# A change to a kernel

A Trainium2 kernel in raw Bass for eight cores. Each change is traced through the code before it is run; then its result is given, and at the end why.

## The inputs

From the reference program:

~~~python
D_MODEL = 2048
BATCH = 32
SEQ = 256
DEPTH = 2
DEC_BATCH = 2
DEC_SEQ = 1024
GRID_W = 64
D_MIX = D_MODEL
D_A = D_MIX // 2
D_B = D_MIX // 4
D_C = D_MIX - D_A - D_B
LRU_BLOCKS = 8
LRU_BW = D_A // LRU_BLOCKS
LRU_C = 8.0
CONV_A_W = 4
FNET_GROUPS = 4
FNET_GW = D_B // FNET_GROUPS
CONV_C_W = 31
D_IN = 2 * D_A + D_B + 2 * D_C
D_FF = ((8 * D_MODEL + 3 * 256 - 1) // (3 * 256)) * 256
N_MOD = 6
EPS = 1e-6
def setup_inputs(seed: int = 0) -> dict:
    key = jax.random.key(seed)
    ks = jax.random.split(key, 32)
    f32 = jnp.float32
    def nrm(k, shape, scale):
        return jax.random.normal(k, shape, f32) * scale
    a0 = jax.random.uniform(ks[12], (DEPTH, 2, D_A), f32, minval=0.9, maxval=0.999)
    return {
        "x_prompt": nrm(ks[0], (BATCH, SEQ, D_MODEL), 1.0),
        "x_sample": nrm(ks[1], (DEC_BATCH, DEC_SEQ, D_MODEL), 1.0),
        "c": nrm(ks[2], (DEC_BATCH, D_MODEL), 1.0),
        "state_lru": nrm(ks[3], (DEC_BATCH, DEPTH, 2, D_A), 1.0),
        "c_ctx": nrm(ks[4], (D_MODEL,), 1.0),
        "w_mod": nrm(ks[5], (DEPTH, D_MODEL, N_MOD * D_MODEL), 0.5 * D_MODEL ** -0.5),
        "b_mod": nrm(ks[6], (DEPTH, N_MOD * D_MODEL), 0.02),
        "norm_mix": 1.0 + nrm(ks[7], (DEPTH, D_MODEL), 0.02),
        "norm_ffn": 1.0 + nrm(ks[8], (DEPTH, D_MODEL), 0.02),
        "w_in": nrm(ks[9], (DEPTH, D_MODEL, D_IN), D_MODEL ** -0.5),
        "conv_a_w": nrm(ks[10], (DEPTH, CONV_A_W, D_A), CONV_A_W ** -0.5),
        "conv_a_b": nrm(ks[11], (DEPTH, D_A), 0.02),
        "lru_wa": nrm(ks[13], (DEPTH, 2, LRU_BLOCKS, LRU_BW, LRU_BW), LRU_BW ** -0.5),
        "lru_ba": nrm(ks[14], (DEPTH, 2, D_A), 0.02),
        "lru_wx": nrm(ks[15], (DEPTH, 2, LRU_BLOCKS, LRU_BW, LRU_BW), LRU_BW ** -0.5),
        "lru_bx": nrm(ks[16], (DEPTH, 2, D_A), 0.02),
        "lru_lam": jnp.log(a0) - jnp.log1p(-a0),
        "conv_c_w": nrm(ks[17], (DEPTH, CONV_C_W, D_C), CONV_C_W ** -0.5),
        "conv_c_b": nrm(ks[18], (DEPTH, D_C), 0.02),
        "ln_c_g": 1.0 + nrm(ks[19], (DEPTH, D_C), 0.02),
        "ln_c_b": nrm(ks[20], (DEPTH, D_C), 0.02),
        "out_norm": 1.0 + nrm(ks[21], (DEPTH, D_MIX), 0.02),
        "w_out": nrm(ks[22], (DEPTH, D_MIX, D_MODEL), D_MIX ** -0.5),
        "w_gu": nrm(ks[23], (DEPTH, D_MODEL, 2 * D_FF), D_MODEL ** -0.5),
        "w_down": nrm(ks[24], (DEPTH, D_FF, D_MODEL), D_FF ** -0.5),
        "final_norm": 1.0 + nrm(ks[25], (D_MODEL,), 0.02),
    }
~~~

## The kernel

This version passes the check below. Parts that the changes do not touch are left out, as marked.

~~~python
import math
from contextlib import ExitStack
import numpy as np
import concourse.bass as bass
import concourse.mybir as mybir
from concourse.bass_utils import run_bass_kernel_spmd
F32 = mybir.dt.float32
BF16 = mybir.dt.bfloat16
AF = mybir.ActivationFunctionType
ALU = mybir.AluOpType
D = 2048
NT = 1280
SEG = 256
NSEG = 5
L = 2
D_A, D_B, D_C = 1024, 512, 512
D_IN = 3584
D_FF = 5632
NHT = D_FF // 128
EPS = 1e-6
CH = [(0, 512), (512, 512), (1024, 256)]
CHSEG = [(0, 2), (2, 2), (4, 1)]
CJ = [0, 0, 1]
BLK = 4096
XW, MW = 21790, 10240
FTO = [0, 1, 2, 3, 4, 5, 6, 7, 8, 9, 13, 14, 15, 10, 11, 12]
PV_LAYER = [("nm", 16), ("nf", 16), ("caw", 32), ("cab", 8), ("ba", 16), ("bx", 16), ("lam", 16),
            ("ccb", 4), ("lng", 4), ("lnb", 4), ("on", 16), ("bmod", 96)]
PV_OFF = {}
# ... lines 30 to 36 left out
NPV = _o
HEAD = 3
COLS = {"out1": 3072, "inB": 2048, "dgC": 31 * 128}
# ... lines 40 to 57 left out
def ffn_nk(q):
    return 8 if q < 5 else 4
def ffn_order(q):
    ts = [q * 8 + tl for tl in range(ffn_nk(q))]
    if q == 0:
        return [(t, c) for c in range(3) for t in ts[:HEAD]] + [(t, c) for t in ts[HEAD:] for c in range(3)]
    return [(t, c) for t in ts for c in range(3)]
FFN_ALL = [tc for q in range(6) for tc in ffn_order(q)]
def plan():
    ev = []
    def use(b, few):
        ev.append((b, True, few))
        ev.append((b, False, few))
# ... lines 71 to 112 left out
def slots(ev):
    ends = {b: i for i, (b, begins, few) in enumerate(ev) if not begins}
    free = [-1] * 5
    out = {}
    for i, (b, begins, few) in enumerate(ev):
        if begins:
            s = min(range(3 if few else 5), key=lambda j: (free[j], j))
            assert free[s] < i
            free[s] = ends[b]
            out[b] = s
    return out
def ffn_of(b):
    if b[0] == "mod":
        return 0 if b[1] or b[2] >= 40 else None
    return b[1] if b[0] in ("gu", "down", "down5") else None
class Sig:
    def __init__(self, sem, counts):
        self.sem, self.counts, self.n, self.known = sem, counts, 0, bool(counts)
    def inc(self, *key, by=1):
        self.n += by
        self.counts[key] = self.n
        return self.sem, by
    def at(self, *key):
        return self.sem, self.counts[key] if self.known else self.counts.get(key, 1)
SIGNALS = [
    "pv", "cv", "h0", "mk", "dsm", "id", "post", *("xin%d" % i for i in range(16)), *("w%d" % i for i in range(5)),
    "lw0", "lw1", "yout", "xst",
    "init", "scv", "mod", "modv", "amod", "lrup", "lrupd", "scth", "xpos",
    "sq", "cs", "rsq", "rec", "dgr", "bc", "rst", "nmt", "hb", "hbv",
    "xa", "xpad", "ph", "conv", "xcb", "gate", "th", "ex", "as2", "sqr", "ya", "gel", "u", "fix", "scan", "st",
    "hsum", "mA",
    "inb", "xbt", "y", "ycp", "p1", "mB",
    "incv", "tg", "glu", "vph", "cc", "vc", "vcb", "vs", "lnm", "lnq", "lnv", "ln", "mC",
    "msc", "op", "tp", "xup",
    "gu", "sil", "actb", "dn", "fin",
]
class Signals:
    def __init__(self, nc, es, counts):
        self.of = {n: Sig(es.enter_context(nc.semaphore("s_" + n)), counts.setdefault(n, {})) for n in SIGNALS}
    def __getitem__(self, n):
        return self.of[n]
def build_once(counts):
    nc = bass.Bass("TRN2", target_bir_lowering=False)
    events = plan()
    blocks = [b for b, begins, _ in events if begins]
    slot_of = slots(events)
    main = {b: i for i, b in enumerate(b for b in blocks if b[0] != "P")}
    nmain = len(main)
    dr = {}
    dr["xT"] = nc.dram_tensor("xT", [128, 16, NT], F32, kind="ExternalInput").ap()
    dr["post"] = nc.dram_tensor("post", [128, 640], F32, kind="ExternalInput").ap()
    dr["cv"] = nc.dram_tensor("cv", [128, 32], F32, kind="ExternalInput").ap()
    dr["h0"] = nc.dram_tensor("h0", [128, L * 2 * 8 * NSEG], F32, kind="ExternalInput").ap()
    dr["mask"] = nc.dram_tensor("mask", [128, 4], F32, kind="ExternalInput").ap()
    dr["pv"] = nc.dram_tensor("pv", [128, NPV], F32, kind="ExternalInput").ap()
    dr["ws"] = nc.dram_tensor("ws", [nmain, 128, BLK], F32, kind="ExternalInput").ap()
    dr["pstr"] = nc.dram_tensor("pstr", [4, 128, BLK], F32, kind="ExternalInput").ap()
    dr["id"] = nc.dram_tensor("id", [128, 128], F32, kind="ExternalInput").ap()
    dr["dsm"] = nc.dram_tensor("dsm", [128, 1280], F32, kind="ExternalInput").ap()
    dr["lruw"] = nc.dram_tensor("lruw", [L * 8, 128, 512], F32, kind="ExternalInput").ap()
    dr["yT"] = nc.dram_tensor("yT", [128, 16, NT], F32, kind="ExternalOutput").ap()
    dr["st"] = nc.dram_tensor("st", [128, L * 2 * 8 * NSEG], F32, kind="ExternalOutput").ap()
    dr["xs"] = nc.dram_tensor("xs", [128, 16, NT], F32).ap()
    with ExitStack() as es:
        def sb(name, shape, dt):
            return es.enter_context(nc.sbuf_tensor("sb_" + name, shape, dt))
# ... lines 179 to 192 left out
        cst = sb("cst", [128, 4], F32)
# ... lines 194 to 197 left out
        rstd = sb("rstd", [128, NT], F32)
# ... lines 199 to 201 left out
        ps = es.enter_context(nc.psum_tensor("ps", [128, 8, 512], F32))
        S = Signals(nc, es, counts)
        block = es.enter_context(nc.Block())
        def f32(reg, off, *shape):
            ap = reg[:, off:off + int(np.prod(shape))]
            return ap.rearrange("p (a b) -> p a b", a=shape[0], b=shape[1]) if len(shape) == 2 else ap
        def b16(reg, off, *shape):
            n = int(np.prod(shape))
            ap = reg[:, off:off + n // 2].bitcast(BF16)[:, 0:n]
            if len(shape) == 2:
                ap = ap.rearrange("p (a b) -> p a b", a=shape[0], b=shape[1])
            if len(shape) == 3:
                ap = ap.rearrange("p (a b c) -> p a b c", a=shape[0], b=shape[1], c=shape[2])
            return ap
# ... lines 216 to 236 left out
        MG = {"A": mA, "B": mB, "C": mC}
        GROUPS = {"A": (8, 0), "B": (4, 8), "C": (4, 12)}
        actb = b16(mr, 0, 8, NT)
        th = f32(mr, 5120, 2, 512)
        tmps = [f32(mr, 5120, 512), f32(mr, 5632, 512), rstd[:, 0:512], rstd[:, 512:1024]]
        dg = f32(xr, 20480, 512)
        def pvc(name, l, col):
            return pv[:, PV_OFF[(name, l)] + col:PV_OFF[(name, l)] + col + 1]
        def pvs(name, l, n):
            return pv[:, PV_OFF[(name, l)]:PV_OFF[(name, l)] + n]
        def modc(l, i, kt, j):
            return modv[:, l, i * 16 + kt, j:j + 1]
        def wblk(b, k):
            s, n = slot_of[b], COLS.get(b[0], BLK)
            ap = wr[:, s, 0:n] if s < 3 else b16(mr, 6144 + 2048 * (s - 3), BLK)[:, 0:n]
            return ap.rearrange("p (k n) -> p k n", k=k, n=n // k)
        def landed(b):
            return S["w%d" % slot_of[b]].at(*b)
# ... lines 255 to 277 left out
        bank_of = {}
        @block.sync
        def _(sp):
            sp.dma_start(out=cvt[:], in_=dr["cv"]).then_inc(*S["cv"].inc(by=16))
            sp.dma_start(out=pv[:], in_=dr["pv"]).then_inc(*S["pv"].inc(by=16))
            sp.dma_start(out=post, in_=dr["post"]).then_inc(*S["post"].inc(by=16))
            for kt in range(16):
                sp.dma_start(out=x[:, kt, :], in_=dr["xT"][:, kt, :]).then_inc(*S["xin%d" % kt].inc(0, by=16))
            sp.dma_start(out=h0t[:], in_=dr["h0"]).then_inc(*S["h0"].inc(by=16))
            sp.dma_start(out=maskt[:], in_=dr["mask"]).then_inc(*S["mk"].inc(by=16))
            for l in range(L):
                src = dr["xT"] if l == 0 else dr["xs"]
                sp.wait_ge(*S["mA"].at(l, 7))
                if l:
                    sp.wait_ge(*S["xst"].at(15, 2))
                for kt in (0, 1, 2, 3, 5, 6, 7, 8, 9):
                    sp.dma_start(out=x[:, kt, :], in_=src[:, kt, :]).then_inc(*S["xin%d" % kt].inc(1 + l, by=16))
                sp.wait_ge(*S["cs"].at(("A", l), 7))
                sp.dma_start(out=x[:, 4, :], in_=src[:, 4, :]).then_inc(*S["xin4"].inc(1 + l, by=16))
                sp.wait_ge(*S["glu"].at(l, 3, 2))
                for kt in (13, 14, 15):
                    sp.dma_start(out=x[:, kt, :], in_=src[:, kt, :]).then_inc(*S["xin%d" % kt].inc(1 + l, by=16))
                sp.wait_ge(*S["mC"].at(l, 1))
                for kt in (10, 11, 12):
                    sp.dma_start(out=x[:, kt, :], in_=src[:, kt, :]).then_inc(*S["xin%d" % kt].inc(1 + l, by=16))
                for c, (t0, W) in enumerate(CH):
                    for kt in range(16):
                        if l == 0:
                            sp.wait_ge(*S["xup"].at(0, "down5", c, kt))
                            sp.dma_start(out=dr["xs"][:, kt, t0:t0 + W],
                                         in_=x[:, kt, t0:t0 + W]).then_inc(*S["xst"].inc(kt, c, by=16))
                        else:
                            sp.wait_ge(*S["fin"].at(kt, c))
                            sp.dma_start(out=dr["yT"][:, kt, t0:t0 + W],
                                         in_=x[:, kt, t0:t0 + W]).then_inc(*S["yout"].inc(kt, c, by=16))
            sp.wait_ge(*S["st"].at(L - 1, 7, 1))
            sp.dma_start(out=dr["st"], in_=stout[:]).then_inc(*S["yout"].inc("st", by=16))
            sp.wait_ge(*S["yout"].at("st"))
        @block.gpsimd
        def _(pool):
            held, inm = {}, set()
            pool.dma_start(out=ident[:], in_=dr["id"]).then_inc(*S["id"].inc(by=16))
            pool.dma_start(out=dsm[:], in_=dr["dsm"]).then_inc(*S["dsm"].inc(by=16))
            for b in blocks:
                if b[0] == "inA":
                    l, n = b[1], b[2]
                    if l or n >= 2:
                        pn = 8 * l + n - 2
                        pool.wait_ge(*S["gate"].at(pn // 8, pn % 8, 5, 1))
                    pool.dma_start(out=lruwb[:, n % 2, :],
                                   in_=dr["lruw"][l * 8 + n]).then_inc(*S["lw%d" % (n % 2)].inc(l, n, by=16))
                s, n = slot_of[b], COLS.get(b[0], BLK)
                if s in held:
                    pool.wait_ge(*consumed(held[s]))
                if s >= 3 and ffn_of(b) is not None and (s, ffn_of(b)) not in inm:
                    inm.add((s, ffn_of(b)))
                    pool.wait_ge(*S["tp"].at(ffn_of(b), "outC", 2, 15))
                held[s] = b
                src = dr["pstr"][b[2]] if b[0] == "P" else dr["ws"][main[b]]
                pool.dma_start(out=wblk(b, n // 128 if n % 512 else 8),
                               in_=src[:, 0:n].rearrange("p (a b) -> p a b", a=n // 128 if n % 512 else 8,
                                                         b=128 if n % 512 else n // 8)).then_inc(*S["w%d" % s].inc(*b, by=16))
        @block.tensor
        def _(pe):
            RINGS = {"main": [0, 1, 2], "gate": [3, 4, 5, 6], "four": [0, 1, 2, 3], "b4": [4], "b5": [5], "b6": [6],
                     "seven": [0, 1, 2, 3, 4, 5, 6]}
            def take(ring, key, release):
                i = ring_at.get(ring, 0)
                ring_at[ring] = i + 1
                bk = RINGS[ring][i % len(RINGS[ring])]
                if owner[bk] is not None:
                    pe.wait_ge(*owner[bk])
                owner[bk] = release
                bank_of[key] = bk
                return bk
            def group(bank, W, pairs, col=0):
                out = ps[:, bank, col:col + W]
                for i, (lt, rh) in enumerate(pairs):
                    ins = pe.matmul(out, lt, rh, start=(i == 0), stop=(i == len(pairs) - 1))
                return ins
            def dense(bank, W, t0, bv, col, rhs, nk):
                return group(bank, W, [(bv[:, kt, col:col + 128], rhs[:, kt, t0:t0 + W]) for kt in range(nk)])
            def mods(l, *at):
                for ml, b in mods_after(l, at):
                    bv = wblk(("mod", ml, b), 16)
                    pe.wait_ge(*landed(("mod", ml, b)))
                    if (ml, b) == (0, 16):
# ... lines 365 to 375 left out
            def tok_sums(bk, col, src, first, last):
                nb = src.shape[1] // 128
                for i in range(nb):
                    ins = pe.matmul(ps[:, bk, col + 2 * i:col + 2 * i + 2], src[:, i * 128:(i + 1) * 128], ones[:, 0:2],
                                    start=first and i == 0, stop=last and i == nb - 1)
                return ins
            def norm_sums(tag, c, i):
                W = CH[c][1]
                if i == 0:
                    last = ("nm", "nf").index(tag[0]) if tag[0] != "fn" else None
                    take(("b4", "b5", "b6")[c], (tag, c),
                         S["fin"].at(15, c) if last is None else S["nmt"].at(tag[1], last, c, 15))
                pe.wait_ge(*S["sq"].at(tag, i, c))
                tok_sums(bank_of[(tag, c)], 0, sqb[:, (3 * i + c if tag == ("nm", 0) else i) % 2, 0:W], i == 0, i == 15).then_inc(*S["cs"].inc(tag, i, c))
            def spread(tag, c, bk):
                W = CH[c][1]
                pe.wait_ge(*S["dgr"].at(tag, c))
                pe.matmul(ps[:, bk, 0:W], onesf[:], dg[:, 0:W], start=True, stop=True).then_inc(*S["bc"].inc(tag, c))
            def norm_spread(tag, c):
                spread(tag, c, bank_of[(tag, c)])
            def group_spread(tag, c):
                spread(tag, c, take("b6", ("bc", tag, c), S["rst"].at(tag, c)))
            def group_sums(l, g, i):
                tag, nt = (g, l), GROUPS[g][0]
                if i == 0:
                    take("b4" if g == "B" else "b5", tag, S["rsq"].at(tag))
                pe.wait_ge(*S["sq"].at(tag, i))
                tok_sums(bank_of[tag], 0, sq2[:, i % 2, :], i == 0, i == nt - 1).then_inc(*S["cs"].inc(tag, i))
            def ln_sums(l, j, c):
                t0, W = CH[c]
                if j == 0 and c == 0:
                    take("b4", ("ln", l), S["lnv"].at(l))
                bk = bank_of[("ln", l)]
                pe.wait_ge(*S["vcb"].at(l, j, c))
                tok_sums(bk, t0 // 64, sqb[:, 0, 0:W], j == 0 and c == 0, False)
                pe.wait_ge(*S["sq"].at(("L", l), j, c))
                tok_sums(bk, 20 + t0 // 64, sqb[:, 1, 0:W], False, j == 3 and c == 2).then_inc(*S["vs"].inc(l, j, c))
            def c_sums(l, j, c):
                t0, W = CH[c]
                tag = ("C", l)
                if j == 0 and c == 0:
                    take("b5", tag, S["rsq"].at(tag))
                pe.wait_ge(*S["sq"].at(tag, j, c))
                tok_sums(bank_of[tag], t0 // 64, sqb[:, (3 * j + c) % 2, 0:W], j == 0 and c == 0,
                         j == 3 and c == 2).then_inc(*S["cs"].inc(tag, j, c))
            def xa(l, n, c):
                b = ("inA", l, n)
                t0, W = CH[c]
                if c == 0:
                    pe.wait_ge(*landed(b))
                if n == 0:
                    pe.wait_ge(*S["hb"].at(l, 0, c, 15))
                    if l == 0:
                        pe.wait_ge(*S["hbv"].at(c, 9))
                bk = take("main", ("xa", l, n, c), S["xpad"].at(l, n, c))
                dense(bk, W, t0, wblk(b, 16), 0, hb, 16).then_inc(*S["xa"].inc(l, n, c))
            def gates(l, n, p):
                lw = lruwb[:, n % 2, :].rearrange("p (g j) -> p g j", g=4, j=128)
                d, c = p // 3, p % 3
                t0, W = CH[c]
                if p == 0:
                    pe.wait_ge(*S["lw%d" % (n % 2)].at(l, n))
                    pe.wait_ge(*S["xcb"].at(l, n))
                for g in range(2):
                    bk = take("gate", ("gate", l, n, p, g), S["th"].at(l, n, p, g))
                    group(bk, W, [(lw[:, 2 * g + d, :], xcb[:, t0:t0 + W])]).then_inc(*S["gate"].inc(l, n, p, g))
            def ya(l, n, c):
                t0, W = CH[c]
                bk = take("main" if n else "gate", ("ya", l, n, c), S["gel"].at(l, n, c))
                dense(bk, W, t0, wblk(("inA", l, n), 16), 128, hb, 16).then_inc(*S["ya"].inc(l, n, c))
            def y_dft(l, tile, parts):
                for s in parts:
                    for st in (2 * s, 2 * s + 1):
                        if st in (0, 4, 8):
                            pe.wait_ge(*S["xbt"].at(l, tile, st // 4))
                        if st % 2 == 0:
                            bk = take("gate", ("y", l, tile, s), S["ycp"].at(l, tile, s))
                        ins = group(bk, 256, [(xbT[:, tile % 2, st * 128:(st + 1) * 128], ccsc)], col=256 * (st % 2))
                    ins.then_inc(*S["y"].inc(l, tile, s))
            def in_b(l, tile, c):
                t0, W = CH[c]
                b = ("inB", l, tile)
                if c == 0:
                    pe.wait_ge(*landed(b))
                bk = take("main", ("inb", l, tile, c), S["xbt"].at(l, tile, c))
                dense(bk, W, t0, wblk(b, 16), 0, hb, 16).then_inc(*S["inb"].inc(l, tile, c))
            def p_dft(l, h, tile):
                Y = Ys[tile]
# ... lines 464 to 598 left out
            def ffn(l):
                for q in range(6):
                    nk = ffn_nk(q)
                    for t, c in ffn_order(q):
                        t0, W = CH[c]
                        b = ("gu", l, t)
                        bv = wblk(b, 16)
                        if c == 0:
                            pe.wait_ge(*landed(b))
                        if t == 0:
                            pe.wait_ge(*S["hb"].at(l, 1, c, 15))
                        for h in range(2):
                            release = S["actb"].at(l, t, c) if h else S["sil"].at(l, t, c)
                            bk = take("seven", ("gu", l, t, c, h), release)
                            dense(bk, W, t0, bv, 128 * h, hb, 16).then_inc(*S["gu"].inc(l, t, c, h))
                        if c == 2:
                            mods(l, "F", t)
                    if q == 5:
                        return
                    for i in range(48):
                        r, fl, c = i // 12, i // 3 % 4, i % 3
                        t0, W = CH[c]
                        b = ("down", l, q, r)
                        if i % 12 == 0:
                            pe.wait_ge(*landed(b))
                        if i < 3:
                            pe.wait_ge(*S["actb"].at(l, q * 8 + nk - 1, c))
                        bk = take("seven", ("dn", l, q, i), S["xup"].at(l, ("F", q), i))
                        dense(bk, W, t0, wblk(b, 8), 128 * fl, actb, nk).then_inc(*S["dn"].inc(l, q, i))
            pe.wait_ge(*S["init"].at())
            pe.wait_ge(*S["scv"].at(2))
# ... lines 630 to 646 left out
        def _(act):
            def square(tag, i, c, k, src):
                W = CH[c][1]
                act.activation(out=sqb[:, k % 2, 0:W], in_=src, func=AF.Square, scale=1.0).then_inc(*S["sq"].inc(tag, i, c))
            def norm_square(tag, c, i):
                t0, W = CH[c]
                if c or i >= 2:
                    pk = 16 * c + i - 2
                    act.wait_ge(*S["cs"].at(tag, pk % 16, pk // 16))
                square(tag, i, c, i, x[:, i, t0:t0 + W])
            def root(tag, c, n):
                if c is None:
                    nb, key = 10, tag
                    act.wait_ge(*(S["cs"].at(tag, n - 1, 2) if tag[0] == "C" else S["cs"].at(tag, n - 1)))
                else:
                    nb, key = CH[c][1] // 128, (tag, c)
                    act.wait_ge(*S["cs"].at(tag, n - 1, c))
                act.activation(out=rt[:, c or 0, 0:nb], in_=ps[:, bank_of[key], 0:2 * nb:2], func=AF.Sqrt,
                               scale=1.0 / (n * 128),
                               bias=cst[:, 0:1]).then_inc(*(S["rsq"].inc(tag) if c is None else S["rsq"].inc(tag, c)))
            def spread_out(tag, c, to):
                t0, W = CH[c]
                act.wait_ge(*S["bc"].at(tag, c))
                act.activation(out=to[:, t0:t0 + W], in_=ps[:, bank_of[("bc", tag, c)], 0:W], func=AF.Copy,
                               scale=1.0).then_inc(*S["rst"].inc(tag, c))
            def shift(l, which, c):
                si = 0 if which == 0 else 3
                t0, W = CH[c]
                act.wait_ge(*S["modv"].at(l, which, 1))
                for kt in range(16):
                    act.wait_ge(*S["nmt"].at(l, which, c, kt))
                    act.activation(out=hb[:, kt, t0:t0 + W], in_=tmps[kt % 4][:, 0:W], func=AF.Identity, scale=1.0,
                                   bias=modc(l, si, kt, CJ[c])).then_inc(*S["hb"].inc(l, which, c, kt))
            def lru_params(l):
                act.activation(out=lrup[:, l, 2, :], in_=pvs("lam", l, 16), func=AF.Exp,
                               scale=-1.0).then_inc(*S["lrup"].inc(l, 0))
                act.wait_ge(*S["lrup"].at(l, 0))
                act.activation(out=lrup[:, l, 2, :], in_=lrup[:, l, 2, :], func=AF.Ln, scale=1.0,
                               bias=cst[:, 1:2]).then_inc(*S["lrup"].inc(l, 1))
            def xpad_in(l, n, c):
                t0, W = CH[c]
                g0, ng = CHSEG[c]
                act.wait_ge(*S["xa"].at(l, n, c))
                act.activation(out=xpads[n % 2][:, g0:g0 + ng, 2:258],
                               in_=ps[:, bank_of[("xa", l, n, c)], 0:W].rearrange("p (a b) -> p a b", a=ng, b=SEG),
                               func=AF.Copy, scale=1.0).then_inc(*S["xpad"].inc(l, n, c))
            def xcb_in(l, n):
                act.wait_ge(*S["conv"].at(l, n, 3))
                act.activation(out=xcb, in_=xcs[n % 2], func=AF.Copy, scale=1.0).then_inc(*S["xcb"].inc(l, n))
            def tanhs(l, n, p):
                d, c = p // 3, p % 3
                t0, W = CH[c]
                for g, to in enumerate((aset[n % 2][d], uset[n % 2][d])):
                    act.wait_ge(*S["gate"].at(l, n, p, g))
                    act.activation(out=to[:, t0:t0 + W], in_=ps[:, bank_of[("gate", l, n, p, g)], 0:W], func=AF.Tanh,
                                   scale=0.5, bias=lrup[:, l, g, d * 8 + n:d * 8 + n + 1]).then_inc(
                                       *S["th"].inc(l, n, p, g))
            def gelu(l, n, c):
                t0, W = CH[c]
                act.wait_ge(*S["ya"].at(l, n, c))
                act.activation(out=Gs[n % 2][:, t0:t0 + W], in_=ps[:, bank_of[("ya", l, n, c)], 0:W],
                               func=AF.Gelu_apprx_tanh, scale=1.0).then_inc(*S["gel"].inc(l, n, c))
            def exp_a(l, n, d):
                a = aset[n % 2][d]
                act.wait_ge(*S["th"].at(l, n, 3 * d + 2, 1))
                act.activation(out=a, in_=a, func=AF.Exp, scale=lrup[:, l, 2, d * 8 + n:d * 8 + n + 1],
                               bias=lrup[:, l, 2, d * 8 + n:d * 8 + n + 1]).then_inc(*S["ex"].inc(l, n, d))
            def square_a(l, n, d):
                act.wait_ge(*S["ex"].at(l, n, d))
                if l or n:
                    pn = 8 * l + n - 1
                    act.wait_ge(*S["u"].at(pn // 8, pn % 8, d, 0))
                act.activation(out=sr[d], in_=aset[n % 2][d], func=AF.Square, scale=1.0).then_inc(*S["as2"].inc(l, n, d))
            def root_a(l, n, d):
                act.wait_ge(*S["as2"].at(l, n, d))
                act.activation(out=sr[d], in_=sr[d], func=AF.Sqrt, scale=-1.0,
                               bias=cst[:, 1:2]).then_inc(*S["sqr"].inc(l, n, d))
            def stage_ab(l):
                act.wait_ge(*S["lrupd"].at(l, 4))
# ... lines 726 to 733 left out
                for n in range(8):
# ... lines 735 to 754 left out
                    if 1 <= n <= 4:
                        for s in range(5):
                            act.wait_ge(*S["y"].at(l, n - 1, s))
                            act.activation(out=Ys[n - 1][:, 2 * s:2 * s + 2, :],
                                           in_=ps[:, bank_of[("y", l, n - 1, s)], 0:512].rearrange(
                                               "p (a b) -> p a b", a=2, b=256),
                                           func=AF.Copy, scale=1.0).then_inc(*S["ycp"].inc(l, n - 1, s))
                    if n < 7:
                        xcb_in(l, n + 1)
            def glu_gate(l, j, c):
                t0, W = CH[c]
                act.wait_ge(*S["incv"].at(l, j, c, 1))
                if j:
                    act.wait_ge(*S["glu"].at(l, j - 1, c))
                act.activation(out=T1[:, t0:t0 + W], in_=ps[:, bank_of[("incv", l, j, c, 1)], 0:W], func=AF.Tanh,
                               scale=0.5).then_inc(*S["tg"].inc(l, j, c))
            def conv_out(l, j, c):
                t0, W = CH[c]
                act.wait_ge(*S["cc"].at(l, j, c))
                act.activation(out=vcs[j][:, t0:t0 + W], in_=ps[:, bank_of[("cc", l, j, c)], 0:W], func=AF.Identity,
                               scale=0.5, bias=pvc("ccb", l, j)).then_inc(*S["vc"].inc(l, j, c))
            def group_square(l, g, i):
                tag = (g, l)
                if i >= 2:
                    act.wait_ge(*S["cs"].at(tag, i - 2))
                elif g == "A":
                    act.wait_ge(*S["cs"].at(("B", l), i + 2))
                if g == "A":
                    act.wait_ge(*S["mA"].at(l, i))
                act.activation(out=sq2[:, i % 2, :], in_=MG[g][:, i, :], func=AF.Square,
                               scale=1.0).then_inc(*S["sq"].inc(tag, i))
            def stage_c(l):
                for c in range(3):
# ... lines 788 to 828 left out
            def ln_parts(l, j, c):
                t0, W = CH[c]
                act.wait_ge(*S["vc"].at(l, j, c))
                if j or c:
                    act.wait_ge(*S["vs"].at(l, (3 * j + c - 1) // 3, (3 * j + c - 1) % 3))
                act.activation(out=sqb[:, 0, 0:W], in_=vcs[j][:, t0:t0 + W], func=AF.Copy,
                               scale=1.0).then_inc(*S["vcb"].inc(l, j, c))
                square(("L", l), j, c, 1, vcs[j][:, t0:t0 + W])
            def stage_out(l):
# ... lines 838 to 841 left out
                act.activation(out=rt[:, 3, :], in_=rt[:, 3, :], func=AF.Sqrt, scale=1.0,
                               bias=cst[:, 0:1]).then_inc(*S["rsq"].inc(("lrs", l)))
                act.wait_ge(*S["msc"].at(l, "A", 7))
                for c in range(3):
                    spread_out(("mean", l), c, mean)
                for c in range(3):
                    spread_out(("lrs", l), c, rstd)
                for j in range(4):
                    act.wait_ge(*S["ln"].at(l, j, 1))
                    act.activation(out=mC[:, j, :], in_=vcs[j], func=AF.Silu, scale=pvc("lng", l, j),
                                   bias=pvc("lnb", l, j)).then_inc(*S["mC"].inc(l, j))
                    act.wait_ge(*S["mC"].at(l, j))
                    for c, (t0, W) in enumerate(CH):
                        k = 3 * j + c
                        if k >= 2:
                            act.wait_ge(*S["cs"].at(("C", l), (k - 2) // 3, (k - 2) % 3))
                        square(("C", l), j, c, k, mC[:, j, t0:t0 + W])
                root(("C", l), None, 4)
                for c in range(3):
                    spread_out(("C", l), c, rstd)
            def tail_pass(l, kind, tag, to):
                for c in range(3):
                    for i in range(16):
                        act.wait_ge(*S["xup"].at(l, kind, c, i))
                        norm_square(tag, c, i)
                    root(tag, c, 16)
                for c in range(3):
                    if to is not None:
                        shift(*to, c)
            def ffn(l):
                act.wait_ge(*S["hb"].at(l, 1, 2, 15))
                for k, (t, c) in enumerate(FFN_ALL):
                    t0, W = CH[c]
                    act.wait_ge(*S["gu"].at(l, t, c, 0))
                    if k >= 2:
                        act.wait_ge(*S["actb"].at(l, *FFN_ALL[k - 2]))
                    act.activation(out=th[:, k % 2, 0:W], in_=ps[:, bank_of[("gu", l, t, c, 0)], 0:W],
                                   func=AF.Silu, scale=1.0).then_inc(*S["sil"].inc(l, t, c))
            act.wait_ge(*S["cv"].at())
            act.activation(out=cvth[:], in_=cvt[:], func=AF.Tanh, scale=0.5).then_inc(*S["scth"].inc())
            act.wait_ge(*S["init"].at())
            act.wait_ge(*S["pv"].at())
            for l in range(L):
                lru_params(l)
            for k in range(48):
                i, c = k // 3, k % 3
                t0, W = CH[c]
                if c == 0:
                    act.wait_ge(*S["xpos"].at(0, i))
                if k >= 2:
                    act.wait_ge(*S["cs"].at(("nm", 0), (k - 2) // 3, (k - 2) % 3))
                square(("nm", 0), i, c, k, x[:, i, t0:t0 + W])
            for c in range(3):
                root(("nm", 0), c, 16)
            act.wait_ge(*S["modv"].at(0, 0, 1))
            act.wait_ge(*S["amod"].at(0, 0, 1))
            for c, (t0, W) in enumerate(CH):
                for kt in range(10, 16):
                    act.wait_ge(*S["nmt"].at(0, 0, c, kt))
                    act.activation(out=hb[:, kt, t0:t0 + W], in_=x[:, kt, t0:t0 + W], func=AF.Identity,
                                   scale=Amod[:, 0, 0, kt, CJ[c]:CJ[c] + 1],
                                   bias=modc(0, 0, kt, CJ[c])).then_inc(*S["hb"].inc(0, 0, c, kt))
            for l in range(L):
                stage_ab(l)
# ... lines 906 to 911 left out
        def _(dve):
            spreads = None
            def recip(tag, c):
                nb = 10 if c is None else CH[c][1] // 128
                r = rt[:, 3 if tag[0] == "lrs" else (c or 0), 0:nb]
                key = (tag,) if c is None else (tag, c)
                dve.wait_ge(*S["rsq"].at(*key))
                dve.reciprocal(out=r, in_=r).then_inc(*S["rec"].inc(*key))
                dve.wait_ge(*S["rec"].at(*key))
            def diagonal(tag, c, r):
                nonlocal spreads
                nb = CH[c][1] // 128
                if spreads is not None:
                    dve.wait_ge(*spreads)
                spreads = S["bc"].at(tag, c)
                dve.tensor_tensor(out=dg[:, 0:128 * nb].rearrange("p (a b) -> p a b", a=nb, b=128),
                                  in0=ident[:].unsqueeze(1).to_broadcast([128, nb, 128]),
                                  in1=r.unsqueeze(2).to_broadcast([128, nb, 128]),
                                  op=ALU.mult).then_inc(*S["dgr"].inc(tag, c))
            def norm_prep(tag, c):
                recip(tag, c)
                diagonal(tag, c, rt[:, c, 0:CH[c][1] // 128])
            def group_prep(tag, c, row=0):
                diagonal(tag, c, rt[:, row, CH[c][0] // 128:(CH[c][0] + CH[c][1]) // 128])
# ... lines 936 to 951 left out
            def lru_params(l):
                dve.tensor_scalar(out=lrup[:, l, 0, :], in0=pvs("ba", l, 16), scalar1=0.5, scalar2=None,
                                  op0=ALU.mult).then_inc(*S["lrupd"].inc(l, 2))
                dve.tensor_scalar(out=lrup[:, l, 1, :], in0=pvs("bx", l, 16), scalar1=0.5, scalar2=None,
                                  op0=ALU.mult).then_inc(*S["lrupd"].inc(l, 3))
                dve.wait_ge(*S["lrup"].at(l, 1))
                dve.tensor_scalar(out=lrup[:, l, 2, :], in0=lrup[:, l, 2, :], scalar1=-4.0, scalar2=None,
                                  op0=ALU.mult).then_inc(*S["lrupd"].inc(l, 4))
            def add_pos(kt, at):
                xv = x[:, kt, 0:1024].rearrange("p (a b) -> p a b", a=16, b=64)
                if kt < 8:
                    tb = post[:, kt * 16:kt * 16 + 16].unsqueeze(2).to_broadcast([128, 16, 64])
                else:
                    tb = post[:, 128 + (kt - 8) * 64:192 + (kt - 8) * 64].unsqueeze(1).to_broadcast([128, 16, 64])
                dve.wait_ge(*S["xin%d" % kt].at(at))
                dve.tensor_tensor(out=xv, in0=xv, in1=tb, op=ALU.add).then_inc(*S["xpos"].inc(at, kt))
            def norm(l, which, c):
                tag = (("nm", "nf")[which], l)
                t0, W = CH[c]
                dve.wait_ge(*S["amod"].at(l, which, 1))
                dve.wait_ge(*S["bc"].at(tag, c))
                for kt in range(16):
                    k = 16 * c + kt
                    if k >= 4:
                        dve.wait_ge(*S["hb"].at(l, which, (k - 4) // 16, (k - 4) % 16))
                    dve.scalar_tensor_tensor(out=tmps[kt % 4][:, 0:W], in0=x[:, kt, t0:t0 + W],
                                             scalar=Amod[:, l, which, kt, CJ[c]:CJ[c] + 1],
                                             in1=ps[:, bank_of[(tag, c)], 0:W],
                                             op0=ALU.mult, op1=ALU.mult).then_inc(*S["nmt"].inc(l, which, c, kt))
                    if c == 0 and kt == 3:
                        norm_prep(tag, 2)
            def scale_group(l, g, i):
                nt, g0 = GROUPS[g]
                dve.wait_ge(*S["rst"].at((g, l), 2))
                dve.scalar_tensor_tensor(out=MG[g][:, i, :], in0=MG[g][:, i, :], scalar=pvc("on", l, g0 + i),
                                         in1=rstd[:, :], op0=ALU.mult, op1=ALU.mult).then_inc(*S["msc"].inc(l, g, i))
            def update(bank, gate, l, ft, c, key):
                t0, W = CH[c]
                dve.scalar_tensor_tensor(out=x[:, ft, t0:t0 + W], in0=ps[:, bank, 0:W], scalar=modc(l, gate, ft, CJ[c]),
                                         in1=x[:, ft, t0:t0 + W], op0=ALU.mult, op1=ALU.add).then_inc(*S["xup"].inc(l, *key))
# ... lines 992 to 1038 left out
            def out_a(l, n):
                u, v = uset[n % 2]
                dve.wait_ge(*S["st"].at(l, n, 1))
                dve.tensor_tensor(out=u, in0=u, in1=v, op=ALU.add).then_inc(*S["hsum"].inc(l, n))
                dve.wait_ge(*S["hsum"].at(l, n))
                dve.wait_ge(*S["gel"].at(l, n, 2))
                dve.tensor_tensor(out=mA[:, n, :], in0=u, in1=Gs[n % 2], op=ALU.mult).then_inc(*S["mA"].inc(l, n))
            def fill(l, n):
                if n < 4:
                    for c, (t0, W) in enumerate(CH):
                        dve.wait_ge(*S["inb"].at(l, n, c))
                        dve.tensor_copy(out=xbT[:, n % 2, t0:t0 + W],
                                        in_=ps[:, bank_of[("inb", l, n, c)], 0:W]).then_inc(*S["xbt"].inc(l, n, c))
                for h in ([n - 4] if n >= 4 else []) + ([4] if n == 7 else []):
                    for tile in range(4):
                        dve.wait_ge(*S["p1"].at(l, h, tile))
                        dve.tensor_copy(out=mB[:, tile, 256 * h:256 * (h + 1)],
                                        in_=ps[:, bank_of[("p1", l, h, tile)], 0:256]).then_inc(*S["mB"].inc(l, h, tile))
            def stage_ab(l):
                conv(l, 0)
                for n in range(8):
                    if n < 7:
                        conv(l, n + 1)
                    fill(l, n)
                    lru(l, n, 0)
                    lru(l, n, 1)
                    out_a(l, n)
# ... lines 1066 to 1106 left out
            def ln_stats(l):
                bk = bank_of[("ln", l)]
                dve.wait_ge(*S["vs"].at(l, 3, 2))
                dve.tensor_scalar(out=rt[:, 1, :], in0=ps[:, bk, 0:20:2], scalar1=1.0 / D_C, scalar2=None,
                                  op0=ALU.mult).then_inc(*S["lnm"].inc(l))
                dve.wait_ge(*S["lnm"].at(l))
                dve.tensor_tensor(out=rt[:, 2, :], in0=rt[:, 1, :], in1=rt[:, 1, :],
                                  op=ALU.mult).then_inc(*S["lnq"].inc(l))
                dve.wait_ge(*S["lnq"].at(l))
                dve.scalar_tensor_tensor(out=rt[:, 3, :], in0=ps[:, bk, 20:40:2], scalar=1.0 / D_C, in1=rt[:, 2, :],
                                         op0=ALU.mult, op1=ALU.subtract).then_inc(*S["lnv"].inc(l))
            def ln_apply(l, j, h):
                if h == 0:
                    dve.wait_ge(*S["rst"].at(("mean", l), 2))
                    dve.tensor_tensor(out=vcs[j], in0=vcs[j], in1=mean, op=ALU.subtract).then_inc(*S["ln"].inc(l, j, 0))
                else:
                    dve.wait_ge(*S["ln"].at(l, j, 0))
                    dve.wait_ge(*S["rst"].at(("lrs", l), 2))
                    dve.tensor_tensor(out=vcs[j], in0=vcs[j], in1=rstd[:, :], op=ALU.mult).then_inc(*S["ln"].inc(l, j, 1))
            def stage_out(l):
                dve.wait_ge(*S["modv"].at(l, 2, 1))
                for i in range(48):
# ... lines 1129 to 1143 left out
                    if 9 <= i <= 14:
                        group_prep((("mean", "lrs")[(i - 9) // 3], l), (i - 9) % 3, (1, 3)[(i - 9) // 3])
                    if 17 <= i <= 24:
                        ln_apply(l, (i - 17) // 2, (i - 17) % 2)
                    if i == 35:
                        recip(("C", l), None)
                    if 36 <= i <= 38:
                        group_prep(("C", l), i - 36)
                    if 42 <= i <= 45:
                        scale_group(l, "C", i - 42)
            def tail_pass(l, kind, gate, tag, to):
                for c in range(3):
                    for ft in range(16):
                        dve.wait_ge(*S["tp"].at(l, kind, c, ft))
                        update(bank_of[("tp", l, kind, c, ft)], gate, l, ft, c, (kind, c, ft))
                        if c and ft == 5:
                            norm_prep(tag, c - 1)
                for c in range(3):
                    after(c, to)
            def after(c, to):
                if to is not None:
                    norm(*to, c)
                    return
                t0, W = CH[c]
                dve.wait_ge(*S["bc"].at(("fn", 0), c))
                for kt in range(16):
                    dve.scalar_tensor_tensor(out=x[:, kt, t0:t0 + W], in0=x[:, kt, t0:t0 + W], scalar=pvc("fn", 0, kt),
                                             in1=ps[:, bank_of[(("fn", 0), c)], 0:W], op0=ALU.mult,
                                             op1=ALU.mult).then_inc(*S["fin"].inc(kt, c))
                    if c == 0 and kt == 3:
                        norm_prep(("fn", 0), 2)
            def ffn(l):
                for q in range(6):
                    for t, c in ffn_order(q):
                        t0, W = CH[c]
                        if l == 0 and t == 4 and c == 0:
                            mod_final(0, 3)
                        dve.wait_ge(*S["sil"].at(l, t, c))
                        dve.wait_ge(*S["gu"].at(l, t, c, 1))
                        if q and t % 8 == 0 and c == 0:
                            dve.wait_ge(*S["dn"].at(l, q - 1, 47))
                        dve.tensor_tensor(out=actb[:, t % 8, t0:t0 + W], in0=th[:, FFN_ALL.index((t, c)) % 2, 0:W],
                                          in1=ps[:, bank_of[("gu", l, t, c, 1)], 0:W],
                                          op=ALU.mult).then_inc(*S["actb"].inc(l, t, c))
                    if q == 5:
                        if l == 0:
                            for part in range(4):
                                mod_final(1, part)
                        return
                    if q == 0:
                        dve.wait_ge(*S["modv"].at(l, 3, 1))
                    for i in range(48):
                        ft, c = i // 3, i % 3
                        dve.wait_ge(*S["dn"].at(l, q, i))
                        update(bank_of[("dn", l, q, i)], 5, l, ft, c, (("F", q), i))
            dve.memset(cst[:, 0:1], EPS)
# ... lines 1200 to 1222 left out
            for c, (t0, W) in enumerate(CH):
                dve.wait_ge(*S["bc"].at(("nm", 0), c))
                for kt in range(16):
                    dve.tensor_tensor(out=x[:, kt, t0:t0 + W], in0=x[:, kt, t0:t0 + W],
# ... lines 1227 to 1246 left out
def build_program():
    counts = {}
    build_once(counts)
    return build_once(counts)
def _fm(v, ntile):
    return np.ascontiguousarray(np.asarray(v, np.float32).reshape(ntile, 128).T)
def _pos_embed():
    t = np.arange(1024)
    r = (t // 64).astype(np.float32)
    col = (t % 64).astype(np.float32)
    nf = D // 4
    omega = (1.0 / (np.float32(10000.0) ** (np.arange(nf, dtype=np.float32) / np.float32(nf)))).astype(np.float32)
    def enc(p):
        ang = (p[:, None] * omega[None, :]).astype(np.float32)
        return np.concatenate([np.sin(ang), np.cos(ang)], axis=-1)
    return np.concatenate([enc(r), enc(col)], axis=-1).astype(np.float32)
def _pos_table():
    pe = _pos_embed().reshape(16, 64, 16, 128)
    by_row = pe[:, 0, 0:8, :].transpose(2, 1, 0).reshape(128, 128)
    by_col = pe[0, :, 8:16, :].transpose(2, 1, 0).reshape(128, 512)
    return np.ascontiguousarray(np.concatenate([by_row, by_col], axis=1))
def _kblock(w, kt):
    ncols = w.shape[1]
    return w.reshape(kt, 128, ncols).transpose(1, 0, 2).reshape(128, kt * ncols)
def _dft_mats():
    def cs(n):
        k = np.arange(n, dtype=np.float64)
        ang = 2.0 * np.pi * np.outer(k, k) / n
        return np.cos(ang), np.sin(ang)
# ... lines 1276 to 1287 left out
    def pblocks(pc, pns):
        out = np.zeros((4, 128, BLK), np.float32)
        for q in range(4):
            out[q, :, 0:2048] = _kblock(pc[:, q * 256:(q + 1) * 256], 8)
            out[q, :, 2048:4096] = _kblock(pns[:, q * 256:(q + 1) * 256], 8)
        return out
# ... lines 1294 to 1299 left out
_CACHE = {}
def prepare_inputs(x_prompt, x_sample, c, state_lru, c_ctx, w_mod, b_mod, norm_mix, norm_ffn, w_in,
# ... lines 1302 to 1314 left out
    def put(name, l, arr):
        o = PV_OFF[(name, l)]
        pv[:, o:o + arr.shape[1]] = arr
# ... lines 1318 to 1385 left out
    for core in range(8):
        if core < 2:
            X = np.concatenate([x_sample[core], x_prompt[core]], axis=0)
            cv0 = c[core]
        else:
            X = np.concatenate([x_prompt[2 + 5 * (core - 2) + i] for i in range(5)], axis=0)
# ... lines 1392 to 1407 left out
def kernel(**inputs):
    f32 = np.float32
    in_maps = prepare_inputs(**inputs)
    if "nc" not in _CACHE:
        _CACHE["nc"] = build_program()
    nc = _CACHE["nc"]
    res = run_bass_kernel_spmd(nc, in_maps, core_ids=list(range(8)))
    return assemble(res.results)
def assemble(results):
# ... lines 1417 to 1420 left out
    for core in range(8):
        r = results[core]
        Y = np.asarray(r["yT"], f32).transpose(2, 1, 0).reshape(NT, D)
# ... lines 1424 to 1436 left out
~~~

## The check

Each version is built for the chip and then run in the instruction-level simulator with its race detector on. The run must end, and the outputs must be finite and agree with the reference within bounds. A version can fail by a data race, a semaphore race, a deadlock, NaN or inf, wrong values, a read of memory that it has not written, or a refusal by the build. The simulator fills memory that was never written with NaN and refuses most reads of bytes that still belong to an earlier tile.

## Change 1, to the kernel above

~~~diff
--- before.py
+++ after.py
@@ -144,7 +144,7 @@
     "inb", "xbt", "y", "ycp", "p1", "mB",
     "incv", "tg", "glu", "vph", "cc", "vc", "vcb", "vs", "lnm", "lnq", "lnv", "ln", "mC",
     "msc", "op", "tp", "xup",
-    "gu", "sil", "actb", "dn", "fin",
+    "gu", "sil", "actb", "dn", "fin", "finp", "fcp", "fgx",
 ]
 class Signals:
     def __init__(self, nc, es, counts):
@@ -307,7 +307,7 @@
                             sp.dma_start(out=dr["xs"][:, kt, t0:t0 + W],
                                          in_=x[:, kt, t0:t0 + W]).then_inc(*S["xst"].inc(kt, c, by=16))
                         else:
-                            sp.wait_ge(*S["fin"].at(kt, c))
+                            sp.wait_ge(*S["finp" if kt % 3 == 2 else "fin"].at(kt, c))
                             sp.dma_start(out=dr["yT"][:, kt, t0:t0 + W],
                                          in_=x[:, kt, t0:t0 + W]).then_inc(*S["yout"].inc(kt, c, by=16))
             sp.wait_ge(*S["st"].at(L - 1, 7, 1))
@@ -337,6 +337,12 @@
                 pool.dma_start(out=wblk(b, n // 128 if n % 512 else 8),
                                in_=src[:, 0:n].rearrange("p (a b) -> p a b", a=n // 128 if n % 512 else 8,
                                                          b=128 if n % 512 else n // 8)).then_inc(*S["w%d" % s].inc(*b, by=16))
+            for c, (t0, W) in enumerate(CH):
+                pool.wait_ge(*S["fcp"].at(c))
+                for kt in range(2, 16, 3):
+                    pool.wait_ge(*S["fgx"].at(kt, c))
+                    pool.tensor_tensor(out=x[:, kt, t0:t0 + W], in0=x[:, kt, t0:t0 + W], in1=rstd[:, t0:t0 + W],
+                                       op=ALU.mult).then_inc(*S["finp"].inc(kt, c))
         @block.tensor
         def _(pe):
             RINGS = {"main": [0, 1, 2], "gate": [3, 4, 5, 6], "four": [0, 1, 2, 3], "b4": [4], "b5": [5], "b6": [6],
@@ -865,9 +871,20 @@
                         act.wait_ge(*S["xup"].at(l, kind, c, i))
                         norm_square(tag, c, i)
                     root(tag, c, 16)
+                    if to is None:
+                        t0, W = CH[c]
+                        for kt in range(2, 16, 3):
+                            act.wait_ge(*S["sq"].at(tag, kt, c))
+                            act.activation(out=x[:, kt, t0:t0 + W], in_=x[:, kt, t0:t0 + W], func=AF.Identity,
+                                           scale=pvc("fn", 0, kt), bias=cst[:, 2:3]).then_inc(*S["fgx"].inc(kt, c))
                 for c in range(3):
                     if to is not None:
                         shift(*to, c)
+                    else:
+                        t0, W = CH[c]
+                        act.wait_ge(*S["bc"].at(tag, c))
+                        act.activation(out=rstd[:, t0:t0 + W], in_=ps[:, bank_of[(tag, c)], 0:W], func=AF.Copy,
+                                       scale=1.0).then_inc(*S["fcp"].inc(c))
             def ffn(l):
                 act.wait_ge(*S["hb"].at(l, 1, 2, 15))
                 for k, (t, c) in enumerate(FFN_ALL):
@@ -1165,10 +1182,10 @@
                     norm(*to, c)
                     return
                 t0, W = CH[c]
-                dve.wait_ge(*S["bc"].at(("fn", 0), c))
-                for kt in range(16):
+                dve.wait_ge(*S["fcp"].at(c))
+                for kt in [k for k in range(16) if k % 3 != 2]:
                     dve.scalar_tensor_tensor(out=x[:, kt, t0:t0 + W], in0=x[:, kt, t0:t0 + W], scalar=pvc("fn", 0, kt),
-                                             in1=ps[:, bank_of[(("fn", 0), c)], 0:W], op0=ALU.mult,
+                                             in1=rstd[:, t0:t0 + W], op0=ALU.mult,
                                              op1=ALU.mult).then_inc(*S["fin"].inc(kt, c))
                     if c == 0 and kt == 3:
                         norm_prep(("fn", 0), 2)
~~~

### Trace

1. Hunks in order.
 - `SIGNALS` gains "finp", "fcp", "fgx": three more semaphores.
 - The store loop on the sync queue picks "finp" for kt 2, 5, 8, 11, 14 and "fin" for the other eleven kt, when l is 1.
 - The gpsimd program gains a loop after its DMA loop: it multiplies x[:, kt, chunk] by rstd[:, chunk] in place, fifteen instructions.
 - The scalar `tail_pass` with `to is None` gains an in-place scaling of x by the "fn" column (bias cst[:, 2:3]) after each `root`, then three copies of PSUM banks 4, 5, 6 into rstd.
 - The vector `after` waits on fcp, not bc; it skips kt % 3 == 2 and reads rstd instead of PSUM.

2. Do the semaphore keys agree between incrementer and waiter? `fin` is incremented per chunk for kt = 0, 1, 3, 4, 6, 7, 9, 10, 12, 13, 15, so its counts are 1..11, 12..22, 23..33. `finp` counts 1..5, 6..10, 11..15. The store of kt 2, chunk 0 waits finp 1; kt 3 waits fin 3; kt 14, chunk 2 waits finp 15. `fgx` follows the same order as finp, and `fcp` is 1, 2, 3. Each new semaphore has one incrementing engine, and each count is taken at issue order there. No wait can be met by some other engine's increment.

3. Another user of `fin` is the release `S["fin"].at(15, c)` in `norm_sums`. Since 15 % 3 is 0, key (15, c) still exists. That release used to mean that DVE had finished reading the bank. The bank is now read by ScalarE, and fin(15, c) comes after DVE's wait on fcp(c), so it still follows the read. The printed code shows no later taker in any case.

4. Scalar scaling, first trip c = 0, kt = 2. The line `act.wait_ge(*S["sq"].at(tag, kt, c))` waits for the square that read x[:, 2, 0:512]. The last writer of those bytes was DVE `update`, ordered by `act.wait_ge(*S["xup"].at(l, kind, c, i))` before that square. Could another engine still read x there? PE takes its sums from sqb, not x. The store to xs runs only for l == 0, and the yT store of kt 2 now waits finp. DVE's `update` for chunk 1 works at columns 512 to 1023, disjoint. The last trip, c = 2, kt = 14, covers columns 1024 to 1279 with the same waits. DVE's `after` leaves kt 14 alone because of `if k % 3 != 2`. The bytes have one owner at a time.

5. Operand legality of that activation. A per-partition scale together with a per-partition bias under AF.Identity is the form already printed for hb (`scale=Amod[...]`, `bias=modc(...)`). `pvc("fn", 0, kt)` is the column DVE used before. In-place input and output are used by `exp_a`.

6. Who writes cst[:, 2:3]? The printed code shows `dve.memset(cst[:, 0:1], EPS)`, and column 1 is used as bias in `root_a` and `lru_params`. No printed line writes or reads column 2. The lines after the EPS memset, 1200 to 1222, are left out. The tensor has four columns, `sb("cst", [128, 4], F32)`, so there is room for a third constant. For the result to be right, column 2 must be zero. Neither its write nor its value can be settled from the printed lines; scalar's `act.wait_ge(*S["init"].at())` would order such a memset. The question stays open as a risk: a read of memory that was not written, or wrong values if nonzero.

7. rstd as target of the copies. Its earlier uses in layer 1 are `scale_group` on DVE and tmps[2], tmps[3] = rstd[:, 0:512], rstd[:, 512:1024]. DVE wrote tmps in `norm` for "nf" and ScalarE read them in `shift`; `ffn` starts with `act.wait_ge(*S["hb"].at(l, 1, 2, 15))`, so those ScalarE reads have finished, and each read waited on nmt. Columns 1024:1280 are not in tmps; their last printed reader is scale_group "C" on DVE. DVE produced the "nf" rows and the down5 `xup` increments later on its FIFO queue. The output projection also depends on the scaled mC, but the PE lines holding that wait are left out. Those later DVE completions are what ScalarE waited on. rstd is its own tensor, apart from the mr slots and th, so late weight DMAs do not touch it.

8. The copy itself: `act.wait_ge(*S["bc"].at(tag, c))`, then a PSUM fp32 read to SBUF fp32. The spread into bank 4, 5 or 6 is complete by bc. PE's next spread goes to the next bank, and ScalarE is now the sole final reader, so no pair of engines meets in one bank here. The earlier `root` read was followed by rsq, rec, dgr and then the spread, as its waits state. The Trainium skill's PSUM page makes the hazard per bank and quadrant; only one engine is in each at that stage.

9. Is there a circular wait? DVE finishes all 48 updates and preps chunks 0 and 1 at ft == 5 of the next chunk. Those preps wait rsq(0) and rsq(1), which ScalarE gives before its added scalings. ScalarE's scalings wait only its own sq. After root(2) ScalarE waits bc(0), whose dgr(0) is already issued; it gives fcp 1. DVE's `after(0)` proceeds with kt 0, 1, 3. Does the prep of chunk 2 survive the filter? `if c == 0 and kt == 3` sits in the loop, and 3 % 3 is 0, so it runs. It waits rsq(2), given before any fcp, and `spreads` = bc(1). Then dgr(2), bc(2), fcp 3. ScalarE blocks on bc(2) after giving fcp 2, while DVE needs only fcp 1 to reach that prep. The order of the PE calls inside its tail is left out; PE's printed waits, dgr and sq, are all met.

10. DVE lost its bc wait in `after`. fcp(c) follows bc(c) on ScalarE, so nothing is lost. dg reuse stays guarded by `spreads`.

11. GpSimd: `tensor_tensor` with x and rstd, both SBUF, fp32, 128 partitions, same partitions in and out. The GPSIMD page of the Trainium skill bars it from PSUM, and no PSUM operand appears. It warns that consecutive Pool instructions are not a barrier between cores; here each instruction reads only what ScalarE wrote, behind fcp(c) and fgx(kt, c). First trip: fcp 1, fgx 1, x[:, 2, 0:512]. Middle: fcp 2, fgx 8, kt 8, columns 512:1024. Last: fcp 3, fgx 15. The loop comes after all weight DMAs, none of which depends on finp, so it holds up no load.

12. Arithmetic: kt 2 gives (x · fn) · rstd, the others (x · fn) · rstd in one instruction; the same up to rounding. The squares behind the norm ran before the scaling. Completion of the stores: the final `wait_ge` on the sync queue waits for yout at its total, which includes all 48 yT stores.

13. Weighing. Orders, banks, counts and the chunk 2 prep hold on the printed lines. The riskiest new access in memory order is Pool's in-place x multiply, closed by `pool.wait_ge(*S["fgx"].at(kt, c))` with fcp. The main open point is cst[:, 2:3] in left-out lines, plausible as an existing zero column. The forecast is that the version passes.

Verdict before the run: it passes the check (chance of passing: 80 in 100).

### Result

The version passed the check. It also gave the right result on a Trainium2 chip.

## Why change 1 passed

A near version failed with a data race:

~~~text
PsumBankConflict: PSUM bank conflict (core 0): Activation READ(ps) and the earlier DVE READ(ps) both use PSUM bank 4, partitions 0-31, and nothing orders them: the earlier instruction is DVE instruction #1895 and engine Activation is only synchronized with DVE instructions through #1892.
[cut]
~~~

From that version to this one:

~~~diff
--- before.py
+++ after.py
@@ -1183,8 +1183,8 @@
                     return
                 t0, W = CH[c]
-                dve.wait_ge(*S["bc"].at(("fn", 0), c))
+                dve.wait_ge(*S["fcp"].at(c))
                 for kt in [k for k in range(16) if k % 3 != 2]:
                     dve.scalar_tensor_tensor(out=x[:, kt, t0:t0 + W], in0=x[:, kt, t0:t0 + W], scalar=pvc("fn", 0, kt),
-                                             in1=ps[:, bank_of[(("fn", 0), c)], 0:W], op0=ALU.mult,
+                                             in1=rstd[:, t0:t0 + W], op0=ALU.mult,
                                              op1=ALU.mult).then_inc(*S["fin"].inc(kt, c))
                     if c == 0 and kt == 3:
~~~

The change could most easily have broken at the PSUM banks that hold the spread final-norm row. In the near version ScalarE already copied that row with `in_=ps[:, bank_of[(tag, c)], 0:W]`, while DVE's `after` still read the same bank through `in1=ps[:, bank_of[(("fn", 0), c)], 0:W]`. Both engines waited only on `bc`, so both could read together. The message names this pair: "Activation READ(ps) and the earlier DVE READ(ps) both use PSUM bank 4, partitions 0-31, and nothing orders them". Bank 4 is the "b4" ring, which `norm_sums` takes for chunk 0.

Two lines remove the conflict. `in1=rstd[:, t0:t0 + W]` takes DVE's read out of PSUM, which leaves ScalarE as the only reader of the spread row. `dve.wait_ge(*S["fcp"].at(c))` makes DVE wait until ScalarE has written that part of rstd.

The deciding rule is that two engines may not use one bank and quadrant at the same time, two reads included. The message reports a breach of it, and the Trainium skill's PSUM page states it, with wrong data among the measured effects.

Pool's in-place product is held by its own waits: `fgx` for the scaled x and `fcp` for rstd. SyncE stores those tiles only after `finp`.

The trace in hindsight. The forecast was right. Step 8 decided it: "ScalarE is now the sole final reader" is exactly what separates this version from the near one, and step 10 shows that the removed `bc` wait is covered through `fcp`.

No step's conclusion is false, but two statements are too wide. Step 7 gives `scale_group` and tmps as rstd's earlier uses in layer 1. It leaves out ScalarE's `spread_out` writes into rstd and DVE's `ln_apply` reads through `in1=rstd[:, :]`. DVE's `scale_group` waits for the writes through `rst`, and the reads come before `scale_group` "C" on DVE's queue, so the same later DVE completions cover them. Step 9 says that ScalarE gives rsq(0) and rsq(1) before its added scalings. That holds only chunk by chunk, since rsq(1) follows the scalings of chunk 0; those wait only on ScalarE's own squares, so no circle arises.

The counts recount correctly: `fin` reaches 33 and `finp` 15, `fgx` for kt 8 in chunk 1 is 8, and kt 3 and kt 15 both stay with DVE.

Step 6 left open whether `cst[:, 2:3]` is written and zero. The pass shows that it is written, and the agreeing outputs make a value that matters unlikely. Step 7 rests partly on the left-out output-projection waits, and step 9 on the left-out order of PE's tail; the pass supports both.

To carry over. When a second engine starts to copy a PSUM row that another engine reads, check that the old reader has moved to the copy and waits for it, or that something orders one read after the other. Reads of one bank and quadrant by two engines conflict even when both wait for the matmul, if nothing orders one read after the other.
